# Two-layer modulated trunk with SSD and mLSTM mixers, fp32 weights

A Trainium2 kernel in Tile, and a series of changes to it. Each change is traced through the code, then its result is given.

The kernel carries 256 tokens of width 2048, held transposed in `xT`, through an SSD layer and an mLSTM layer, both modulated from `cond`, and through a final norm. A list `items` drives it: each weight tile is loaded by DMA into `raw`, split into F32R `hi` and `lo`, and multiplied into `pj` banks, with loads and splits running a few items ahead of the matmuls. Generators in `gens` are stepped by `run_bg`, once per weight half and further where `finish` or the last loop drains them, and emit the convolutions, gates and per-group work, using the four `ms` banks that `misc()` hands out. Python gates fix only the order in which instructions are emitted. The framework derives the semaphores from tile accesses, and a tile waits at its first write until one of its tag's slots is free.

## The inputs

The reference program's inputs, by name, type and shape:

~~~text
x: float32 [1, 256, 2048]
c: float32 [1, 2048]
norm_w: float32 [2, 2048]
ada_w: float32 [2, 2048, 6144]
ada_b: float32 [2, 6144]
ssd_w_in: float32 [1, 2048, 10304]
ssd_conv_w: float32 [1, 4, 6144]
ssd_conv_b: float32 [1, 6144]
ssd_dt_bias: float32 [1, 64]
ssd_a_log: float32 [1, 64]
ssd_d: float32 [1, 64]
ssd_norm_w: float32 [1, 4096]
ssd_w_out: float32 [1, 4096, 2048]
ml_w_in: float32 [1, 2048, 16400]
ml_conv_w: float32 [1, 4, 4096]
ml_conv_b: float32 [1, 4096]
ml_igate_b: float32 [1, 8]
ml_fgate_b: float32 [1, 8]
ml_norm_w: float32 [1, 4096]
ml_w_out: float32 [1, 4096, 2048]
final_norm_w: float32 [2048]
~~~

## The kernel

This version passes the check below.

~~~python
from contextlib import ExitStack
import concourse.bass as bass
import concourse.tile as tile
from concourse import mybir
from concourse.masks import make_identity
from concourse._compat import with_exitstack
F32 = mybir.dt.float32
F32R = mybir.dt.float32r
AF = mybir.ActivationFunctionType
ALU = mybir.AluOpType
P = 128
T = 256
D = 2048
KC = D // P
NG = 8
EPS = 1e-6
_VEC = [("c", 16), ("nw0", 16), ("nw1", 16), ("ab0", 48), ("ab1", 48), ("scw", 192), ("scb", 48),
        ("dsk", 32), ("snw", 32), ("mcw", 128), ("mcb", 32), ("mnw", 32), ("fnw", 16),
        ("dtb", 1), ("alog", 1), ("gb", 1)]
VOFF = {}
_o = 0
for _n, _w in _VEC:
    VOFF[_n] = (_o, _w)
    _o += _w
NV = _o
PRE = [("bc", 0), ("bc", 1), ("x", 0), ("x", 1), ("z", 0), ("z", 1), ("x", 2), ("z", 2)]
POST = [("dt", 0), ("z", 3, (0, 4)), ("x", 3, (0, 8)), ("op", (0, 1, 2), (0, 4)),
        ("bc", 2), ("z", 4, (1, 2)), ("x", 4, (1, 2)), ("bc", 3, (1, 2)), ("z", 5, (1, 4)), ("x", 5, (1, 4)),
        ("z", 6, (1, 3)), ("x", 6, (1, 3)), ("z", 7, (1, 3)), ("x", 7, (1, 3)),
        ("op", (3, 4, 5), (1, 6)), ("op", (6, 7))]
@with_exitstack
def trunk_kernel(ctx, tc, xt, vecs, ada, wdt, wss, wso, wgt, wml, wmo, outT):
    nc = tc.nc
    PS = bass.MemoryType.PSUM
    cp = ctx.enter_context(tc.tile_pool(name="cp", bufs=1))
    wp = ctx.enter_context(tc.tile_pool(name="wp", bufs=4))
    sp = ctx.enter_context(tc.tile_pool(name="sp", bufs=2))
    pj = ctx.enter_context(tc.tile_pool(name="pj", bufs=4, space=PS))
    pm = ctx.enter_context(tc.tile_pool(name="pm", bufs=4, space=PS))
    uid = [0]
    def nm(s):
        uid[0] += 1
        return f"{s}{uid[0]}"
    def misc():
        return pm.tile([P, 512], F32, tag="ms", name=nm("ms"))
    def act(out, in_, func, **kw):
        nc.scalar.activation(out, in_, func, **kw)
    def stt(out, a, s, b, op0, op1):
        nc.vector.scalar_tensor_tensor(out, a, s, b, op0, op1)
    V = cp.tile([P, NV], F32, tag="V", name="V")
    xT = cp.tile([P, KC, T], F32, tag="xT", name="xT")
    hT = cp.tile([P, KC, 2 * T], F32R, tag="hT", name="hT")
    ident = cp.tile([P, P], F32, tag="ident", name="ident")
    ones = cp.tile([P, P], F32, tag="ones", name="ones")
    mask = cp.tile([P, 384], F32, tag="mask", name="mask")
    nhalf = cp.tile([P, 2], F32, tag="nhalf", name="nhalf")
    cond = cp.tile([P, 16], F32, tag="cond", name="cond")
    mod = [cp.tile([P, 48], F32, tag=f"mod{i}", name=f"mod{i}") for i in range(2)]
    amul = [cp.tile([P, 16], F32, tag=f"am{i}", name=f"am{i}") for i in range(2)]
    def vec(n, i=0, w=1):
        o, _ = VOFF[n]
        return V[:, o + i:o + i + w]
    nc.sync.dma_start(V, vecs)
    for i in range(4):
        nc.sync.dma_start(xT[:, 4 * i:4 * i + 4, :], xt[:, 4 * i:4 * i + 4, :])
    make_identity(nc, ident)
    nc.vector.memset(ones, 1.0)
    nc.vector.memset(mask, 1.0)
    nc.vector.memset(nhalf, -0.5)
    for c0 in (0, 256):
        nc.gpsimd.affine_select(mask[:, c0:c0 + P], mask[:, c0:c0 + P], [[1, P]], ALU.is_ge, 0.0,
                                base=0, channel_multiplier=-1)
    tc0 = sp.tile([P, 16], F32, tag="tc0", name="tc0", bufs=1)
    act(tc0, vec("c", 0, 16), AF.Tanh, scale=0.5)
    stt(cond, tc0, 1.0, vec("c", 0, 16), ALU.add, ALU.mult)
    nc.vector.tensor_scalar(cond, cond, 0.5, None, ALU.mult)
    items = []
    class Unit:
        def __init__(self, kind, nblk, nk, ntile, actk, done, before=None, park=None):
            self.kind, self.nblk, self.nk, self.ntile = kind, nblk, nk, ntile
            self.actk, self.done, self.before = actk, done, before
            self.banks = None
            self.park = park
            self.ktot = nk * 2 * ntile
    def add_unit(unit, srcs):
        assert len(srcs) == unit.ntile
        for i, s in enumerate(srcs):
            items.append(dict(kind="w", src=s, unit=unit, ti=i))
    def ada_items(layer, cc):
        return [dict(kind="a", src=ada[layer, cc, q], layer=layer, cc=cc, q=q) for q in range(4)]
    gens = []
    class Bg:
        def __init__(self, g):
            self.g, self.over = g, False
        def step(self):
            if not self.over:
                try:
                    next(self.g)
                except StopIteration:
                    self.over = True
            return not self.over
    def spawn(g):
        b = Bg(g)
        gens.append(b)
        return b
    def run_bg():
        for b in list(gens):
            b.step()
            if b.over:
                gens.remove(b)
    def finish(bs):
        while not all(b.over for b in bs):
            run_bg()
    acc_tiles = {}
    def ada_work(it):
        layer, cc, q = it["layer"], it["cc"], it["q"]
        raw = it["raw"]
        if q == 0:
            acc_tiles[layer, cc] = sp.tile([P, 512], F32, tag="adaacc", name=nm("aacc"), bufs=1)
        acc = acc_tiles[layer, cc]
        for kk in range(4):
            k = 4 * q + kk
            if k == 0:
                nc.vector.tensor_scalar(acc, raw[0][:, 0:512], cond[:, 0:1], None, ALU.mult)
            else:
                stt(acc, raw[kk // 2][:, kk % 2 * 512:(kk % 2 + 1) * 512], cond[:, k:k + 1], acc, ALU.mult, ALU.add)
        if q == 3:
            ps = misc()
            for b in range(4):
                nc.tensor.transpose(ps[:, b * P:(b + 1) * P], acc[:, b * P:(b + 1) * P], ident)
            sm = sp.tile([P, 4], F32, tag="asum", name=nm("asum"))
            for b in range(4):
                act(ps[:, b * P:(b + 1) * P], ps[:, b * P:(b + 1) * P], AF.Copy, accum_out=sm[:, b:b + 1])
            m = mod[layer][:, 4 * cc:4 * cc + 4]
            nc.vector.tensor_tensor(m, sm, vec(f"ab{layer}", 4 * cc, 4), ALU.add)
            if 4 <= cc < 8:
                j = 4 * cc - 16
                stt(amul[layer][:, j:j + 4], m, 1.0, vec(f"nw{layer}", j, 4), ALU.add, ALU.mult)
    def load(it):
        it["raw"] = []
        for half in range(2):
            raw = wp.tile([P, 1024], F32, tag="raw", name=nm("raw"), bufs=6)
            nc.sync.dma_start(raw, it["src"][:, 1024 * half:1024 * (half + 1)])
            it["raw"].append(raw)
    def split(it, half):
        hi = wp.tile([P, 1024], F32R, tag="hi", name=nm("hi"))
        lo = wp.tile([P, 1024], F32R, tag="lo", name=nm("lo"))
        r = it["raw"][half]
        act(hi, r, AF.Copy)
        nc.vector.tensor_tensor(lo, r, hi.bitcast(F32), ALU.subtract)
        it[half] = (hi, lo)
    def mm(it, half):
        u = it["unit"]
        hi, lo = it.pop(half)
        fresh = half == 0 and (it["ti"] == 0 or u.park is not None)
        if fresh:
            if u.before and it["ti"] == 0:
                u.before()
            nb = 2 if u.kind == "tm" else (u.nblk + 1) // 2
            u.banks = [pj.tile([P, 512], F32, tag="pj", name=nm("pj")) for _ in range(nb)]
        nc_cols = 1024 // u.nk
        k0 = (it["ti"] * 2 + half) * u.nk
        if u.kind == "fm":
            for b in range(u.nblk):
                bank, off = u.banks[b // 2], (b % 2) * T
                for kk in range(u.nk):
                    k = k0 + kk
                    ah, al = u.actk(k)
                    w0 = kk * nc_cols + b * P
                    first = fresh and kk == 0 and b % 2 == 0
                    last = kk == u.nk - 1 and half == 1 and (u.park is not None or it["ti"] == u.ntile - 1)
                    o = bank[:, off:off + T]
                    nc.tensor.matmul(o, hi[:, w0:w0 + P], ah, start=first, stop=False, skip_group_check=True)
                    nc.tensor.matmul(o, hi[:, w0:w0 + P], al, start=False, stop=False, skip_group_check=True)
                    nc.tensor.matmul(o, lo[:, w0:w0 + P], ah, start=False, stop=last, skip_group_check=True)
        else:
            for kk in range(u.nk):
                k = k0 + kk
                ah, al = u.actk(k)
                wh, wl = hi[:, kk * 512:(kk + 1) * 512], lo[:, kk * 512:(kk + 1) * 512]
                for tb in range(2):
                    s = slice(tb * P, (tb + 1) * P)
                    o = u.banks[tb]
                    nc.tensor.matmul(o, ah[:, s], wh, start=(k == 0), stop=False)
                    nc.tensor.matmul(o, al[:, s], wh, start=False, stop=False)
                    nc.tensor.matmul(o, ah[:, s], wl, start=False, stop=(k == u.ktot - 1))
        if half == 0:
            return
        if u.park is not None:
            dst = u.park()
            for i, bk in enumerate(u.banks):
                if it["ti"] == 0:
                    act(dst[i], bk, AF.Copy)
                else:
                    nc.vector.tensor_tensor(dst[i], dst[i], bk, ALU.add)
            u.banks = dst
        if it["ti"] == u.ntile - 1:
            u.done(u.banks)
    def stat_to_bcast(v):
        r = sp.tile([P, 2], F32, tag="rs", name=nm("rs"))
        nc.gpsimd.tensor_tensor(r, v, nhalf, ALU.pow)
        return r
    def bcast(r):
        dg = sp.tile([P, T], F32, tag="gb", name=nm("dg"))
        for tb in range(2):
            nc.vector.tensor_scalar(dg[:, tb * P:(tb + 1) * P], ones, r[:, tb:tb + 1], None, ALU.mult)
        rb = misc()
        for tb in range(2):
            nc.tensor.transpose(rb[:, tb * P:(tb + 1) * P], dg[:, tb * P:(tb + 1) * P], ident)
        return rb[:, 0:T]
    def token_sq(u, outs):
        for tb in range(2):
            ps = misc()
            for b in range(4):
                nc.tensor.transpose(ps[:, b * P:(b + 1) * P], u[:, b, tb * P:(tb + 1) * P], ident)
            act(ps, ps, AF.Square, accum_out=outs[tb])
    class RowStat:
        def __init__(self):
            self.ss = sp.tile([P, 2, 4], F32, tag="xss", name=nm("xss"))
        def add(self, u):
            token_sq(xT[:, 4 * u:4 * u + 4, :], [self.ss[:, tb, u:u + 1] for tb in range(2)])
        def rstd(self):
            v = sp.tile([P, 2], F32, tag="vs", name=nm("vs"))
            nc.vector.tensor_reduce(v, self.ss, axis=mybir.AxisListType.X, op=ALU.add)
            nc.vector.tensor_scalar(v, v, 1.0 / D, EPS, ALU.mult, ALU.add)
            return bcast(stat_to_bcast(v))
    rb_sb = cp.tile([P, T], F32, tag="rbs", name="rbs")
    def make_h(layer, st):
        rb = st.rstd()
        nc.vector.tensor_copy(rb_sb, rb)
    def h_chunk(layer, k):
        tmp = sp.tile([P, T], F32, tag="t1", name=nm("htmp"), bufs=3)
        sh = mod[layer][:, k:k + 1]
        stt(tmp, xT[:, k, :], amul[layer][:, k:k + 1], rb_sb, ALU.mult, ALU.mult)
        act(hT[:, k, 0:T], tmp, AF.Identity, bias=sh)
        stt(hT[:, k, T:2 * T], tmp, sh, hT[:, k, 0:T].bitcast(F32), ALU.add, ALU.subtract)
    def h_act(k):
        return hT[:, k, 0:T], hT[:, k, T:2 * T]
    def softplus(x, out):
        w = sp.tile([P, 3, T], F32, tag="e6", name=nm("spw"))
        e, z, z2 = w[:, 0, :], w[:, 1, :], w[:, 2, :]
        stt(e, x, -1.0, x, ALU.mult, ALU.min)
        act(e, e, AF.Exp)
        nc.vector.tensor_scalar(z, e, 2.0, None, ALU.add)
        nc.vector.reciprocal(z, z)
        nc.vector.tensor_tensor(z, z, e, ALU.mult)
        nc.vector.tensor_tensor(z2, z, z, ALU.mult)
        nc.vector.tensor_scalar(e, z2, 2.0 / 15.0, None, ALU.mult)
        for n_ in (13, 11, 9, 7, 5, 3):
            stt(e, e, 2.0 / n_, z2, ALU.add, ALU.mult)
        stt(e, e, 2.0, z, ALU.add, ALU.mult)
        stt(out, x, 0.0, e, ALU.max, ALU.add)
    def silu2(bank, dest2):
        t = sp.tile([P, 2, T], F32, tag="th", name=nm("th"))
        act(t, bank, AF.Tanh, scale=0.5)
        stt(dest2, t, 1.0, bank, ALU.add, ALU.mult)
    def pair(bank):
        return bank.rearrange("p (b t) -> p b t", b=2)
    def gen_z(banks, dest):
        for i, bk in enumerate(banks):
            silu2(pair(bk), dest[:, 2 * i:2 * i + 2, :])
            yield
    def gen_conv(banks, wn, bn, blks, dest):
        for i, bk in enumerate(banks):
            for j in range(2):
                cb = blks[2 * i + j]
                src = bk[:, j * T:(j + 1) * T]
                d = dest[:, 2 * i + j, :]
                act(d, src, AF.Identity, scale=vec(wn, 4 * cb + 3), bias=vec(bn, cb))
                for s in (1, 2, 3):
                    stt(d[:, s:T], src[:, 0:T - s], vec(wn, 4 * cb + 3 - s), d[:, s:T], ALU.mult, ALU.add)
            yield
            silu2(dest[:, 2 * i:2 * i + 2, :], dest[:, 2 * i:2 * i + 2, :])
            yield
    def norm_write(w_, rb, nwt, nwi, y):
        for b in range(4):
            stt(w_[:, b, :], w_[:, b, :], nwt(nwi + b), rb, ALU.mult, ALU.mult)
        act(y[:, :, 0:T], w_, AF.Copy)
        nc.vector.tensor_tensor(y[:, :, T:2 * T], w_, y[:, :, 0:T].bitcast(F32), ALU.subtract)
    ytiles = {}
    def y_act(groups):
        def f(k):
            y = ytiles[groups[k // 4]]
            return y[:, k % 4, 0:T], y[:, k % 4, T:2 * T]
        return f
    def op_done(layer, u, st, last):
        def f(banks):
            for b in range(4):
                k = 4 * u + b
                src = banks[b // 2][:, (b % 2) * T:(b % 2 + 1) * T]
                stt(xT[:, k, :], src, mod[layer][:, 32 + k:33 + k], xT[:, k, :], ALU.mult, ALU.add)
            if last:
                st.add(u)
        return f
    held = {}
    def add_out_pass(layer, groups, st, last, waits, w_src, after=None):
        tag = (layer, groups[-1])
        for u in range(4):
            def before(u=u):
                if u == 0:
                    finish([held[layer, g] for g in groups])
            d = op_done(layer, u, st, last)
            def done(banks, d=d, u=u):
                d(banks)
                if u == 3:
                    passes.add(tag)
                    if after:
                        after()
            add_unit(Unit("fm", 4, 2, len(groups), y_act(groups), done, before), [w_src[g, u] for g in groups])
    passes = set()
    st0 = RowStat()
    for u in range(4):
        st0.add(u)
    make_h(0, st0)
    dtT = cp.tile([P, 2, 64], F32, tag="dtT", name="dtT")
    acT = cp.tile([P, 3, 64], F32, tag="acT", name="acT")
    acs = cp.tile([P, T], F32, tag="rowA", name="acs")
    dsk = cp.tile([P, 32], F32, tag="dskh", name="dskh")
    nc.vector.tensor_scalar(dsk, vec("dsk", 0, 32), 0.5, None, ALU.mult)
    cbm = {}
    xs_t, sz_t, z_done, x_done, cb_done = {}, {}, {}, {}, {}
    def dt_done(banks):
        def g():
            bk = banks[0][:, 0:T]
            rw = sp.tile([P, 4, T], F32, tag="a4", name="dtrow")
            dt, tmp = rw[:, 0, :], rw[:, 1, :]
            nc.vector.tensor_scalar(tmp, bk, vec("dtb"), None, ALU.add)
            softplus(tmp, dt)
            yield
            na = sp.tile([P, 1], F32, tag="na", name="na", bufs=1)
            act(na, vec("alog"), AF.Exp)
            nc.vector.tensor_scalar(na, na, -1.0, None, ALU.mult)
            nc.vector.tensor_scalar(tmp, dt, na, None, ALU.mult)
            for c in range(2):
                s = slice(c * P, (c + 1) * P)
                nc.vector.tensor_tensor_scan(acs[:, s], ones, tmp[:, s], 0.0, ALU.mult, ALU.add)
            cr = tmp[:, 0:P]
            nc.vector.tensor_scalar(cr, acs[:, 0:P], -1.0, acs[:, P - 1:P], ALU.mult, ALU.add)
            yield
            p1, p2 = misc(), misc()
            for c in range(2):
                nc.tensor.transpose(p1[:, c * P:(c + 1) * P], dt[:, c * P:(c + 1) * P], ident)
                nc.tensor.transpose(p2[:, c * P:(c + 1) * P], acs[:, c * P:(c + 1) * P], ident)
            nc.tensor.transpose(p2[:, 2 * P:3 * P], cr, ident)
            nc.vector.tensor_scalar(dtT, p1[:, 0:T].rearrange("p (c h) -> p c h", c=2)[:, :, 0:64],
                                    0.5, None, ALU.mult)
            nc.vector.tensor_copy(acT, p2[:, 0:384].rearrange("p (c h) -> p c h", c=3)[:, :, 0:64])
            yield
        held["dt"] = spawn(g())
    def bc_done(j):
        def f(banks):
            bc = sp.tile([P, 4, T], F32, tag="s4c", name=nm("bc"))
            def g():
                yield from gen_conv(banks, "scw", "scb", [32 + 2 * j, 33 + 2 * j, 40 + 2 * j, 41 + 2 * j], bc)
                for i in range(2):
                    ps = misc()
                    nc.tensor.matmul(ps[:, 0:T], bc[:, i, 0:P], bc[:, 2 + i, :], start=True, stop=True)
                    nc.tensor.matmul(ps[:, T:384], bc[:, i, P:T], bc[:, 2 + i, P:T], start=True, stop=True)
                    m = sp.tile([P, 384], F32, tag="cbm", name=nm("cbm"), bufs=4)
                    stt(m, ps[:, 0:384], 0.25, mask, ALU.mult, ALU.mult)
                    cbm[2 * j + i] = m
                    yield
            held["bc", j] = spawn(g())
        return f
    def xs_done(g):
        def f(banks):
            def conv():
                yield from gate_ok(lambda: g < 2 or held[0, g - 2].over)
                xs_t[g] = sp.tile([P, 4, T], F32, tag="s4b", name=nm("xs"))
                yield from gen_conv(banks, "scw", "scb", [4 * g + b for b in range(4)], xs_t[g])
            x_done[g] = spawn(conv())
            held[0, g] = spawn(gen_ssd(g))
        return f
    def z_fin(g):
        def f(banks):
            if banks[0].space == PS:
                sz_t[g] = sp.tile([P, 4, T], F32, tag="s4a", name=nm("sz"))
            else:
                i = [t for t in PRE].index(("z", g))
                sz_t[g] = atile[i // 2][:, 1024 * (i % 2):1024 * (i % 2 + 1)].rearrange("p (b t) -> p b t", b=4)
            z_done[g] = spawn(gen_z(banks, sz_t[g]))
        return f
    def gate_ok(cond_fn):
        while not cond_fn():
            yield
    decayed = set()
    def gen_ssd(g):
        acb, E = [None, None], [None, None]
        def rows(j):
            acb[j] = sp.tile([P, 4, T], F32, tag="a4", name=nm("acb"))
            h0 = 8 * g + 4 * j
            for h in range(4):
                nc.gpsimd.dma_start(acb[j][0:1, h, :], acs[h0 + h:h0 + h + 1, :])
            fl = acb[j].rearrange("p h t -> p (h t)")
            nc.gpsimd.partition_broadcast(fl, fl[0:1, :])
        def decay(j):
            e = E[j] = sp.tile([P, 4, 384], F32, tag="e6", name=nm("E"))
            for h in range(4):
                hh = 8 * g + 4 * j + h
                a = acb[j][:, h, :]
                act(e[:, h, 0:P], a[:, 0:P], AF.Relu, scale=-1.0, bias=acT[:, 0, hh:hh + 1])
                act(e[:, h, 256:384], a[:, P:T], AF.Relu, scale=-1.0, bias=acT[:, 1, hh:hh + 1])
                act(e[:, h, P:T], a[:, P:T], AF.Exp, bias=acT[:, 2, hh:hh + 1])
            dg = e.rearrange("p h (c t) -> p h c t", c=3)[:, :, 0:3:2, :]
            act(dg, dg, AF.Exp, scale=-1.0)
        yield from gate_ok(lambda: "dt" in held and held["dt"].over and (g == 0 or g - 1 in decayed))
        rows(0)
        rows(1)
        yield
        decay(0)
        yield
        yield from gate_ok(lambda: held["bc", g // 2].over and x_done[g].over)
        xs = xs_t[g]
        X = sp.tile([P, 2, 8, 64], F32, tag="s4c", name=nm("X"))
        for tb in range(2):
            ps = misc()
            for b in range(4):
                nc.tensor.transpose(ps[:, b * P:(b + 1) * P], xs[:, b, tb * P:(tb + 1) * P], ident)
            nc.vector.tensor_tensor(X[:, tb], ps.rearrange("p (h d) -> p h d", h=8),
                                    dtT[:, tb, 8 * g:8 * g + 8].unsqueeze(2).broadcast_to([P, 8, 64]), ALU.mult)
        yield
        for j in range(2):
            if j:
                decay(1)
                decayed.add(g)
                yield
            nc.vector.tensor_tensor(E[j], E[j], cbm[g].unsqueeze(1).broadcast_to([P, 4, 384]), ALU.mult)
            yield
            for b in range(2):
                ps = misc()
                for i in range(2):
                    h = 2 * b + i
                    o = ps[64 * i:64 * i + 64, :]
                    xh = 4 * j + h
                    nc.tensor.matmul(o[:, 0:T], X[:, 0, xh, :], E[j][:, h, 0:T], start=True, stop=False,
                                     skip_group_check=True)
                    nc.tensor.matmul(o[:, P:T], X[:, 1, xh, :], E[j][:, h, T:384], start=False, stop=True,
                                     skip_group_check=True)
                bb = 2 * j + b
                stt(xs[:, bb, :], xs[:, bb, :], dsk[:, 4 * g + bb:4 * g + bb + 1], ps[:, 0:T], ALU.mult, ALU.add)
                yield
        yield from gate_ok(lambda: g in z_done and z_done[g].over)
        sz = sz_t[g]
        nc.vector.tensor_tensor(xs, xs, sz, ALU.mult)
        yield
        v = sp.tile([P, 2], F32, tag="vs", name=nm("vs"))
        token_sq(xs, [v[:, tb:tb + 1] for tb in range(2)])
        nc.vector.tensor_scalar(v, v, 1.0 / 512, 4 * EPS, ALU.mult, ALU.add)
        r = stat_to_bcast(v)
        yield
        rb = bcast(r)
        yield
        if g in (3, 7):
            yield from gate_ok(lambda: (0, 2 if g == 3 else 5) in passes)
        ytiles[g] = wp.tile([P, 4, 2 * T], F32R, tag="y", name=nm("y"), bufs=4)
        norm_write(xs, rb, lambda i: vec("snw", i), 4 * g, ytiles[g])
        yield
    st1 = RowStat()
    def ssd_unit(tok, park=None):
        kind, n = tok
        if kind == "bc":
            u, done = n, bc_done(n)
        elif kind == "z":
            u, done = 4 + 2 * n, z_fin(n)
        else:
            u, done = 5 + 2 * n, xs_done(n)
        return Unit("fm", 4, 2, 4, h_act, done, park=park), [wss[u, q] for q in range(4)]
    def to_layer1():
        make_h(1, st1)
        for k in range(KC):
            h_chunk(1, k)
    atile = {}
    def parker(i):
        def f():
            if i // 2 not in atile:
                atile[i // 2] = wp.tile([P, 2048], F32, tag="y", name=nm("park"), bufs=4)
            o = 1024 * (i % 2)
            return [atile[i // 2][:, o + 512 * j:o + 512 * (j + 1)] for j in range(2)]
        return f
    pre = [ssd_unit(tok, parker(i)) for i, tok in enumerate(PRE)]
    for cc in range(4):
        items.extend(ada_items(0, cc + 4))
        items.extend(ada_items(0, cc))
        items.append(dict(kind="h", layer=0, ks=range(4 * cc, 4 * cc + 4)))
        for u, srcs in pre:
            items.append(dict(kind="w", src=srcs[cc], unit=u, ti=cc))
    n0 = len(items)
    exq = {0: [], 1: []}
    exq[0] = [a for cc in range(8, 12) for a in ada_items(0, cc)]
    exq[1] = [a for cc in range(8) for a in ada_items(1, cc)]
    npass = sum(1 for t in POST if t[0] == "op")
    ip = 0
    for tok in POST:
        n = len(items)
        if tok[0] == "dt":
            add_unit(Unit("fm", 1, 8, 1, h_act, dt_done), [wdt])
        elif tok[0] == "op":
            ip += 1
            add_out_pass(0, tok[1], st1, ip == npass, None, wso, after=to_layer1 if ip == npass else None)
        else:
            add_unit(*ssd_unit(tok[:2]))
        for q, cnt in tok[2:]:
            mine, exq[q] = exq[q][:cnt], exq[q][cnt:]
            new = items[n:]
            out, e = [], 0
            for i, it in enumerate(new):
                out.append(it)
                while e < len(mine) and (e + 1) * len(new) <= (i + 1) * len(mine):
                    out.append(mine[e])
                    e += 1
            items[n:] = out + mine[e:]
    assert not exq[0] and not exq[1], (len(exq[0]), len(exq[1]))
    def interleave(start, extra, upto=None):
        w = items[start:]
        n = len(w) if upto is None else upto
        out, e = [], 0
        for i, it in enumerate(w):
            out.append(it)
            while e < len(extra) and (e + 1) * n <= (i + 1) * len(extra):
                out.append(extra[e])
                e += 1
        out.extend(extra[e:])
        items[start:] = out
    m1 = len(items)
    eT = cp.tile([P, 2, 8], F32, tag="eT", name="eT")
    ncT = cp.tile([P, 2, 8], F32, tag="ncT", name="ncT")
    G = cp.tile([P, T], F32, tag="rowA", name="G")
    mnw = cp.tile([P, 32], F32, tag="mnwh", name="mnwh")
    nc.vector.tensor_scalar(mnw, vec("mnw", 0, 32), 0.5, None, ALU.mult)
    def gates_done(banks):
        def g():
            bk = banks[0][:, 0:T]
            rw = sp.tile([P, 4, T], F32, tag="a4", name="gaterow")
            xx, lf = rw[:, 0, :], rw[:, 1, :]
            ip = sp.tile([P, T], F32, tag="t1", name="ip", bufs=3)
            nc.vector.tensor_scalar(xx, bk, vec("gb"), None, ALU.add)
            nc.vector.memset(ip, 0.0)
            act(ip[0:8, :], xx[32:40, :], AF.Copy)
            yield
            nc.vector.tensor_scalar(xx, xx, -1.0, None, ALU.mult)
            softplus(xx, lf)
            yield
            nc.vector.tensor_scalar(lf, lf, -1.0, None, ALU.mult)
            for_scan = sp.tile([P, T], F32, tag="t1", name="onesr", bufs=3)
            nc.vector.memset(for_scan, 1.0)
            bc = xx
            nc.vector.tensor_tensor_scan(bc, for_scan, lf, 0.0, ALU.mult, ALU.add)
            nc.vector.tensor_tensor(ip, ip, bc, ALU.subtract)
            nc.vector.tensor_tensor_scan(G, ip, ip, 0.0, ALU.max, ALU.max)
            nc.vector.tensor_tensor(lf, bc, G, ALU.add)
            yield
            p1, p2 = misc(), misc()
            for c in range(2):
                nc.tensor.transpose(p1[:, c * P:(c + 1) * P], lf[:, c * P:(c + 1) * P], ident)
                nc.tensor.transpose(p2[:, c * P:(c + 1) * P], ip[:, c * P:(c + 1) * P], ident)
            act(eT, p1[:, 0:T].rearrange("p (c h) -> p c h", c=2)[:, :, 0:8], AF.Exp, scale=-1.0)
            nc.vector.tensor_scalar(ncT, p2[:, 0:T].rearrange("p (c h) -> p c h", c=2)[:, :, 0:8],
                                    -1.0, None, ALU.mult)
            yield
        held["gates"] = spawn(g())
    qk_t, v_t, to_t, zp_t = {}, {}, {}, {}
    qk_d, o_d, zp_d = {}, {}, {}
    def qk_done(h):
        def f(banks):
            qk_t[h] = sp.tile([P, 4, T], F32, tag="a4", name=nm("qk"))
            qk_d[h] = spawn(gen_conv(banks, "mcw", "mcb", [2 * h, 2 * h + 1, 16 + 2 * h, 17 + 2 * h], qk_t[h]))
            held[1, h] = spawn(gen_ml(h))
        return f
    def v_done(h):
        def f(banks):
            v_t[h] = sp.tile([P, 2, 512], F32, tag="s4c", name=nm("v"))
            for tb in range(2):
                act(v_t[h][:, tb, :], banks[tb], AF.Copy)
        return f
    def o_done(h):
        def f(banks):
            to_t[h] = sp.tile([P, 4, T], F32, tag="s4b", name=nm("to"))
            for i in range(2):
                act(to_t[h][:, 2 * i:2 * i + 2, :], pair(banks[i]), AF.Tanh, scale=0.5)
        return f
    def zp_done(h):
        def f(banks):
            zp_t[h] = sp.tile([P, 4, T], F32, tag="s4a", name=nm("zp"))
            zp_d[h] = spawn(gen_z(banks, zp_t[h]))
        return f
    def gen_ml(h):
        yield from gate_ok(lambda: held["gates"].over)
        Gb = sp.tile([P, T], F32, tag="gb", name=nm("Gb"))
        nc.gpsimd.dma_start(Gb[0:1, :], G[h:h + 1, :])
        nc.gpsimd.partition_broadcast(Gb, Gb[0:1, :])
        yield
        EP = sp.tile([P, 2, 384], F32, tag="e6", name=nm("EP"))
        e, pp = EP[:, 0, :], EP[:, 1, :]
        act(e[:, 0:P], Gb[:, 0:P], AF.Relu, bias=ncT[:, 0, h:h + 1])
        act(e[:, P:T], Gb[:, P:T], AF.Relu, bias=ncT[:, 0, h:h + 1])
        act(e[:, T:384], Gb[:, P:T], AF.Relu, bias=ncT[:, 1, h:h + 1])
        act(e, e, AF.Exp, scale=-1.0)
        stt(e, e, 1.0 / 64, mask, ALU.mult, ALU.mult)
        yield from gate_ok(lambda: qk_d[h].over)
        q, k = qk_t[h][:, 0:2, :], qk_t[h][:, 2:4, :]
        ps = misc()
        for c in range(2):
            nc.tensor.matmul(ps[:, 0:T], k[:, c, 0:P], q[:, c, :], start=(c == 0), stop=(c == 1))
        for c in range(2):
            nc.tensor.matmul(ps[:, T:384], k[:, c, P:T], q[:, c, P:T], start=(c == 0), stop=(c == 1))
        yield
        nc.vector.tensor_tensor(pp, ps[:, 0:384], e, ALU.mult)
        yield
        dps = misc()
        nc.tensor.transpose(dps[:, 0:P], pp[:, 0:P], ident)
        nc.tensor.transpose(dps[:, P:T], pp[:, P:T], ident)
        nc.tensor.transpose(dps[:, T:384], pp[:, T:384], ident)
        den = sp.tile([P, 2], F32, tag="den", name=nm("den"))
        act(dps[:, 0:P], dps[:, 0:P], AF.Copy, accum_out=den[:, 0:1])
        act(dps[:, P:384], dps[:, P:384], AF.Copy, accum_out=den[:, 1:2])
        stt(den, den, -1.0, den, ALU.mult, ALU.max)
        nc.vector.tensor_tensor(den, den, eT[:, :, h], ALU.max)
        nc.vector.reciprocal(den, den)
        yield
        yield from gate_ok(lambda: h in v_t and h in to_t)
        v, to = v_t[h], to_t[h]
        for b in range(4):
            ps = misc()
            nc.tensor.matmul(ps[:, 0:T], v[:, 0, b * P:(b + 1) * P], pp[:, 0:T], start=True, stop=False,
                             skip_group_check=True)
            nc.tensor.matmul(ps[:, P:T], v[:, 1, b * P:(b + 1) * P], pp[:, T:384], start=False, stop=True,
                             skip_group_check=True)
            stt(to[:, b, :], to[:, b, :], 1.0, ps[:, 0:T], ALU.add, ALU.mult)
            yield
        ss = sp.tile([P, 2], F32, tag="ss2", name=nm("ss2"))
        token_sq(to, [ss[:, tb:tb + 1] for tb in range(2)])
        yield
        v2 = sp.tile([P, 2], F32, tag="vs", name=nm("vs"))
        r2 = sp.tile([P, 2], F32, tag="r2", name=nm("r2"))
        nc.vector.tensor_tensor(r2, den, den, ALU.mult)
        stt(v2, ss, 1.0 / 512, r2, ALU.mult, ALU.mult)
        nc.vector.tensor_scalar(v2, v2, 4 * EPS, None, ALU.add)
        r = stat_to_bcast(v2)
        nc.vector.tensor_tensor(r, r, den, ALU.mult)
        yield
        rb = bcast(r)
        yield
        yield from gate_ok(lambda: h in zp_d and zp_d[h].over)
        zp = zp_t[h]
        nc.vector.tensor_tensor(to, to, zp, ALU.mult)
        yield
        if h in (3, 7):
            yield from gate_ok(lambda: (1, h - 1 if h == 3 else 5) in passes)
        ytiles[h] = wp.tile([P, 4, 2 * T], F32R, tag="y", name=nm("y"), bufs=4)
        norm_write(to, rb, lambda i: mnw[:, i:i + 1], 4 * h, ytiles[h])
        yield
    def ml_unit(u, kind, done):
        add_unit(Unit(kind, 4, 2, 4, h_act, done), [wml[u, q] for q in range(4)])
    st2 = RowStat()
    add_unit(Unit("fm", 1, 8, 1, h_act, gates_done), [wgt])
    for h in range(NG):
        ml_unit(4 * h, "fm", qk_done(h))
        ml_unit(4 * h + 1, "tm", v_done(h))
        ml_unit(4 * h + 2, "fm", o_done(h))
        ml_unit(4 * h + 3, "fm", zp_done(h))
        if h == 3:
            add_out_pass(1, (0, 1, 2), st2, False, None, wmo)
    add_out_pass(1, (3, 4, 5), st2, False, None, wmo)
    def final():
        rb = st2.rstd()
        nc.vector.tensor_copy(rb_sb, rb)
        for i in range(4):
            o = sp.tile([P, 4, T], F32, tag=("s4a", "s4b")[i % 2], name=nm("o"))
            for b in range(4):
                k = 4 * i + b
                stt(o[:, b, :], xT[:, k, :], vec("fnw", k), rb_sb, ALU.mult, ALU.mult)
            nc.sync.dma_start(outT[:, 4 * i:4 * i + 4, :], o)
    add_out_pass(1, (6, 7), st2, True, None, wmo, after=final)
    interleave(m1, [a for cc in range(8, 12) for a in ada_items(1, cc)], upto=40)
    halves = []
    for n, it in enumerate(items):
        if it["kind"] == "w":
            halves.append((n, 0))
            halves.append((n, 1))
        else:
            halves.append((n, None))
    LOOK_LOAD, LOOK_SPLIT = 3, 3
    loads = [it for it in items if it["kind"] != "h"]
    for n, it in enumerate(loads):
        it["ln"] = n
    nload = [0]
    def prep(j):
        n, half = halves[j]
        it = items[n]
        if it["kind"] == "h":
            for k in it["ks"]:
                h_chunk(it["layer"], k)
            return
        while nload[0] < min(len(loads), it["ln"] + LOOK_LOAD):
            load(loads[nload[0]])
            nload[0] += 1
        if it["kind"] == "a":
            ada_work(it)
        else:
            split(it, half)
    done_prep = 0
    for j in range(len(halves)):
        n, half = halves[j]
        look = j
        cnt = 0
        while look + 1 < len(halves) and cnt < LOOK_SPLIT:
            look += 1
            if items[halves[look][0]]["kind"] == "w":
                cnt += 1
        while done_prep <= look:
            prep(done_prep)
            done_prep += 1
        if items[n]["kind"] != "w":
            continue
        run_bg()
        mm(items[n], half)
    while gens:
        run_bg()
def _tiles(w, cols, nk):
    import numpy as np
    k, n = w.shape[0], len(cols) * P
    a = np.empty((k, n), w.dtype)
    for i, c in enumerate(cols):
        a[:, i * P:(i + 1) * P] = w[:, c:c + P]
    a = a.reshape(k // (nk * P), nk, P, n)
    return np.ascontiguousarray(a.transpose(0, 2, 1, 3)).reshape(k // (nk * P), P, nk * n)
def _layout(i):
    import numpy as np
    f = lambda v: np.asarray(v)
    pk = lambda v: f(v).reshape(-1, P).T
    vecs = np.zeros((P, NV), np.float32)
    def put(n, a):
        o, w = VOFF[n]
        vecs[:a.shape[0], o:o + w] = a
    put("c", pk(i["c"]))
    for l in range(2):
        put(f"nw{l}", pk(f(i["norm_w"])[l]))
        put(f"ab{l}", pk(f(i["ada_b"])[l]))
    cw = lambda w: f(w).reshape(4, -1, P).transpose(2, 1, 0).reshape(P, -1)
    put("scw", cw(f(i["ssd_conv_w"])[0]))
    put("scb", pk(f(i["ssd_conv_b"])[0]))
    put("dsk", pk(np.repeat(f(i["ssd_d"])[0], 64)))
    put("snw", pk(f(i["ssd_norm_w"])[0]))
    put("mcw", cw(f(i["ml_conv_w"])[0]))
    put("mcb", pk(f(i["ml_conv_b"])[0]))
    put("mnw", pk(f(i["ml_norm_w"])[0]))
    put("fnw", pk(f(i["final_norm_w"])))
    put("dtb", f(i["ssd_dt_bias"])[0].reshape(64, 1))
    put("alog", f(i["ssd_a_log"])[0].reshape(64, 1))
    o = VOFF["gb"][0]
    vecs[0:8, o] = f(i["ml_fgate_b"])[0]
    vecs[32:40, o] = f(i["ml_igate_b"])[0]
    xt = np.ascontiguousarray(f(i["x"])[0].T.reshape(KC, P, T).transpose(1, 0, 2))
    aw = f(i["ada_w"])
    ada = np.ascontiguousarray(aw.reshape(2, 4, 4, P, 12, 512).transpose(0, 4, 1, 3, 2, 5)).reshape(2, 12, 4, P, 2048)
    ws = f(i["ssd_w_in"])[0]
    wdt = np.zeros((P, 16, P), np.float32)
    wdt[:, :, 0:64] = ws[:, 10240:10304].reshape(16, P, 64).transpose(1, 0, 2)
    su = [[8192 + 128 * (2 * j + a) for a in range(2)] + [9216 + 128 * (2 * j + a) for a in range(2)]
          for j in range(4)]
    for g in range(8):
        su.append([512 * g + 128 * b for b in range(4)])
        su.append([4096 + 512 * g + 128 * b for b in range(4)])
    wss = np.stack([_tiles(ws, u, 4) for u in su])
    wm = f(i["ml_w_in"])[0]
    mu = []
    for h in range(8):
        mu.append([256 * h, 256 * h + 128, 2048 + 256 * h, 2048 + 256 * h + 128])
        for base in (4096, 8192, 12288):
            mu.append([base + 512 * h + 128 * b for b in range(4)])
    wml = np.stack([_tiles(wm, u, 4) for u in mu])
    wgt = np.zeros((P, 16, P), np.float32)
    wgt[:, :, 32:40] = wm[:, 16384:16392].reshape(16, P, 8).transpose(1, 0, 2)
    wgt[:, :, 0:8] = wm[:, 16392:16400].reshape(16, P, 8).transpose(1, 0, 2)
    ou = [[512 * u + 128 * b for b in range(4)] for u in range(4)]
    outw = lambda w: np.stack([_tiles(w, u, 4) for u in ou], axis=1)
    return {"xt": xt, "vecs": vecs, "ada": ada, "wdt": wdt.reshape(P, 2048), "wss": wss,
            "wso": outw(f(i["ssd_w_out"])[0]), "wgt": wgt.reshape(P, 2048), "wml": wml,
            "wmo": outw(f(i["ml_w_out"])[0])}
_ORDER = ["xt", "vecs", "ada", "wdt", "wss", "wso", "wgt", "wml", "wmo"]
def kernel(**inputs):
    import numpy as np
    import concourse.bacc as bacc
    from concourse.bass_utils import run_bass_kernel_spmd
    arrays = {f"in_{k}": v for k, v in _layout(inputs).items()}
    nc = bacc.Bacc("TRN2", target_bir_lowering=False, num_devices=1)
    args = [nc.dram_tensor(f"in_{k}", arrays[f"in_{k}"].shape, F32, kind="ExternalInput").ap() for k in _ORDER]
    out = nc.dram_tensor("outT", (P, KC, T), F32, kind="ExternalOutput").ap()
    with tile.TileContext(nc) as tc:
        trunk_kernel(tc, *args, out)
    r = run_bass_kernel_spmd(nc, [arrays], core_ids=[0])
    o = r.results[0]["outT"]
    return np.ascontiguousarray(o.transpose(1, 0, 2).reshape(D, T).T).reshape(1, T, D)
~~~

## The check

Each version is built for the chip and then run in the instruction-level simulator with its race detector on. The run must end, and the outputs must be finite and agree with the reference within bounds. A version can fail by a data race (a PSUM bank conflict among them), a semaphore race, a deadlock, NaN or inf, wrong values, a read of memory that it has not written, or a refusal by the build. The simulator fills memory that was never written with NaN and refuses most reads of bytes that still belong to an earlier tile. Tile gives a tile its slot at its first write; tiles of one tag take their slots in the order in which the code first writes them, while other ready work may be reordered; a deadlock over slots is found when the kernel is built.

## Change 1, to the kernel above

~~~diff
--- before.py
+++ after.py
@@ -356,7 +356,7 @@
                     ps = misc()
                     nc.tensor.matmul(ps[:, 0:T], bc[:, i, 0:P], bc[:, 2 + i, :], start=True, stop=True)
                     nc.tensor.matmul(ps[:, T:384], bc[:, i, P:T], bc[:, 2 + i, P:T], start=True, stop=True)
-                    m = sp.tile([P, 384], F32, tag="cbm", name=nm("cbm"), bufs=4)
+                    m = sp.tile([P, 384], F32, tag="cbm", name=nm("cbm"), bufs=3)
                     stt(m, ps[:, 0:384], 0.25, mask, ALU.mult, ALU.mult)
                     cbm[2 * j + i] = m
                     yield
~~~

The change lowers `bufs` from 4 to 3 for the `cbm` tag, the masked `bc` products that each group's `gen_ssd` reads. Two things are to be checked: whether the fourth `cbm` tile's first write waits only on reads of an earlier one that can be issued without that write, and whether the `ms` banks left while its `ps` is held are enough for those reads to be reached.

In the last `PRE` round `bc_done(0)` and `bc_done(1)` emit `stt(m, ps[:, 0:384], 0.25, mask, ALU.mult, ALU.mult)` four times. `dt` comes later in `items`, and `gen_ssd(0)` waits for `held["dt"].over`, so the fourth write stands before both reads of `cbm[0]` and waits for them. Those reads multiply `E[0]` and `E[1]`. They need `acs`, `acT`, the `a4` rows and two `e6` slots, and `E[1]` takes the softplus tile's slot. None of this reads `cbm[3]`, which belongs to `gen_ssd(3)`.

The waiting `ps` keeps one of four `ms` banks. Of the other three, `dt_done` needs two at once, `p1` and `p2`, which the copies into `dtT` and `acT` release. Other `misc()` tiles there are released by their own reads.

Later writes find their reads already emitted. `("bc", 2)` follows a pass whose `before` finishes groups 0 to 2, and group 3 reads `cbm[3]` by the end of that pass. Group 4's second multiply precedes the write of `cbm[7]` by four steps.

Verdict: it passes the check.

Result: the version passed the check.

## Change 2, to the kernel above

~~~diff
--- before.py
+++ after.py
@@ -24,6 +24,7 @@
     _o += _w
 NV = _o
 PRE = [("bc", 0), ("bc", 1), ("x", 0), ("x", 1), ("z", 0), ("z", 1), ("x", 2), ("z", 2)]
+PE_SC = True
 POST = [("dt", 0), ("z", 3, (0, 4)), ("x", 3, (0, 8)), ("op", (0, 1, 2), (0, 4)),
         ("bc", 2), ("z", 4, (1, 2)), ("x", 4, (1, 2)), ("bc", 3, (1, 2)), ("z", 5, (1, 4)), ("x", 5, (1, 4)),
         ("z", 6, (1, 3)), ("x", 6, (1, 3)), ("z", 7, (1, 3)), ("x", 7, (1, 3)),
@@ -277,6 +278,13 @@
             stt(w_[:, b, :], w_[:, b, :], nwt(nwi + b), rb, ALU.mult, ALU.mult)
         act(y[:, :, 0:T], w_, AF.Copy)
         nc.vector.tensor_tensor(y[:, :, T:2 * T], w_, y[:, :, 0:T].bitcast(F32), ALU.subtract)
+    def sq_sums(u, sqt):
+        act(sqt, u, AF.Square)
+        nc.vector.tensor_tensor(sqt[:, 0:2, :], sqt[:, 0:2, :], sqt[:, 2:4, :], ALU.add)
+        nc.vector.tensor_tensor(sqt[:, 0, :], sqt[:, 0, :], sqt[:, 1, :], ALU.add)
+    def sq_mm(sqt, ps):
+        for tb in range(2):
+            nc.tensor.matmul(ps[:, tb:tb + 1], sqt[:, 0, tb * P:(tb + 1) * P], ones[:, 0:1], start=True, stop=True)
     ytiles = {}
     def y_act(groups):
         def f(k):
@@ -289,8 +297,8 @@
                 k = 4 * u + b
                 src = banks[b // 2][:, (b % 2) * T:(b % 2 + 1) * T]
                 stt(xT[:, k, :], src, mod[layer][:, 32 + k:33 + k], xT[:, k, :], ALU.mult, ALU.add)
-            if last:
-                st.add(u)
+                if last:
+                    st.add(k)
         return f
     held = {}
     def add_out_pass(layer, groups, st, last, waits, w_src, after=None):
@@ -627,13 +635,15 @@
                              skip_group_check=True)
             stt(to[:, b, :], to[:, b, :], 1.0, ps[:, 0:T], ALU.add, ALU.mult)
             yield
-        ss = sp.tile([P, 2], F32, tag="ss2", name=nm("ss2"))
-        token_sq(to, [ss[:, tb:tb + 1] for tb in range(2)])
-        yield
+        sqt = sp.tile([P, 4, T], F32, tag="e6", name=nm("sq"))
+        sq_sums(to, sqt)
+        yield
+        ps = misc()
+        sq_mm(sqt, ps)
         v2 = sp.tile([P, 2], F32, tag="vs", name=nm("vs"))
         r2 = sp.tile([P, 2], F32, tag="r2", name=nm("r2"))
         nc.vector.tensor_tensor(r2, den, den, ALU.mult)
-        stt(v2, ss, 1.0 / 512, r2, ALU.mult, ALU.mult)
+        stt(v2, ps[:, 0:2], 1.0 / 512, r2, ALU.mult, ALU.mult)
         nc.vector.tensor_scalar(v2, v2, 4 * EPS, None, ALU.add)
         r = stat_to_bcast(v2)
         nc.vector.tensor_tensor(r, r, den, ALU.mult)
~~~

The change replaces the transposes of `token_sq` in `gen_ml` by squares summed in `sqt` and one-column matmuls against `ones`, and moves `st.add` into the block loop of `op_done`. Two things are to be checked: whether every index passed to `st.add` selects the intended columns of `xT` and `ss`, and whether both columns of `ps` hold complete sums when `v2` is computed.

`op_done` sets `k = 4 * u + b` with `u` and `b` each running from 0 to 3, so `st.add(k)` receives 0 to 15. `RowStat.add` takes its argument as a group of four chunks: it slices `xT[:, 4 * u:4 * u + 4, :]`, and `xT` has `KC` = 16 chunks. `last` first holds in layer 0's pass over groups 6 and 7. Unit 0 passes 0, 1, 2 and 3, whose slices end at 4, 8, 12 and 16. Unit 1 begins with `k` = 4 and asks for chunks 16 to 19, beyond the tile, so the build stops at that `st.add(k)`.

The four accepted calls hide a second fault: `st.add(1)` measures chunks 4 to 7 before unit 1 updates them. Only a run would show those wrong values, and the slice is met first.

In `sq_mm` each column is one complete matmul over 128 partitions. The second `start=True` clears written-bits and leaves column 0's data, so both sums hold. `gen_ml` belongs to layer 1, which is traced after the failing call.

Verdict: the build refuses it.

Result: the version was refused by the build.

~~~text
IndexError: slice (Some(16), Some(20), None) for dimension 1 is out of range [0, 16] for [128, 16, 256]
  line 199, in mm: u.done(u.banks)
  line 312, in done: d(banks)
  line 301, in f: st.add(k)
  line 222, in add: token_sq(xT[:, 4 * u:4 * u + 4, :], [self.ss[:, tb, u:u + 1] for tb in range(2)])
~~~

## Change 3, to the kernel above

~~~diff
--- before.py
+++ after.py
@@ -116,26 +116,27 @@
         layer, cc, q = it["layer"], it["cc"], it["q"]
         raw = it["raw"]
         if q == 0:
-            acc_tiles[layer, cc] = sp.tile([P, 512], F32, tag="adaacc", name=nm("aacc"), bufs=1)
+            acc_tiles[layer, cc] = sp.tile([P, 1024], F32, tag="adaacc", name=nm("aacc"), bufs=1)
         acc = acc_tiles[layer, cc]
-        for kk in range(4):
-            k = 4 * q + kk
+        for kk in range(2):
+            k = 2 * q + kk
             if k == 0:
-                nc.vector.tensor_scalar(acc, raw[0][:, 0:512], cond[:, 0:1], None, ALU.mult)
+                nc.vector.tensor_scalar(acc, raw[0], cond[:, 0:1], None, ALU.mult)
             else:
-                stt(acc, raw[kk // 2][:, kk % 2 * 512:(kk % 2 + 1) * 512], cond[:, k:k + 1], acc, ALU.mult, ALU.add)
-        if q == 3:
-            ps = misc()
-            for b in range(4):
-                nc.tensor.transpose(ps[:, b * P:(b + 1) * P], acc[:, b * P:(b + 1) * P], ident)
-            sm = sp.tile([P, 4], F32, tag="asum", name=nm("asum"))
-            for b in range(4):
-                act(ps[:, b * P:(b + 1) * P], ps[:, b * P:(b + 1) * P], AF.Copy, accum_out=sm[:, b:b + 1])
-            m = mod[layer][:, 4 * cc:4 * cc + 4]
-            nc.vector.tensor_tensor(m, sm, vec(f"ab{layer}", 4 * cc, 4), ALU.add)
-            if 4 <= cc < 8:
-                j = 4 * cc - 16
-                stt(amul[layer][:, j:j + 4], m, 1.0, vec(f"nw{layer}", j, 4), ALU.add, ALU.mult)
+                stt(acc, raw[kk], cond[:, k:k + 1], acc, ALU.mult, ALU.add)
+        if q == 7:
+            sm = sp.tile([P, 8], F32, tag="asum", name=nm("asum"))
+            for j in range(2):
+                ps = misc()
+                for b in range(4):
+                    sl = slice(b * P, (b + 1) * P)
+                    nc.tensor.transpose(ps[:, sl], acc[:, j * 512 + b * P:j * 512 + (b + 1) * P], ident)
+                    act(ps[:, sl], ps[:, sl], AF.Copy, accum_out=sm[:, 4 * j + b:4 * j + b + 1])
+                o = (4 * cc + 16 * j) if cc < 4 else (32 + 8 * (cc - 4) + 4 * j)
+                m = mod[layer][:, o:o + 4]
+                nc.vector.tensor_tensor(m, sm[:, 4 * j:4 * j + 4], vec(f"ab{layer}", o, 4), ALU.add)
+                if j and cc < 4:
+                    stt(amul[layer][:, 4 * cc:4 * cc + 4], m, 1.0, vec(f"nw{layer}", 4 * cc, 4), ALU.add, ALU.mult)
     def load(it):
         it["raw"] = []
         for half in range(2):
@@ -262,19 +263,23 @@
             yield
     def gen_conv(banks, wn, bn, blks, dest):
         for i, bk in enumerate(banks):
+            d = dest[:, 2 * i:2 * i + 2, :]
+            src = pair(bk)
             for j in range(2):
                 cb = blks[2 * i + j]
-                src = bk[:, j * T:(j + 1) * T]
-                d = dest[:, 2 * i + j, :]
-                act(d, src, AF.Identity, scale=vec(wn, 4 * cb + 3), bias=vec(bn, cb))
-                for s in (1, 2, 3):
-                    stt(d[:, s:T], src[:, 0:T - s], vec(wn, 4 * cb + 3 - s), d[:, s:T], ALU.mult, ALU.add)
-            yield
-            silu2(dest[:, 2 * i:2 * i + 2, :], dest[:, 2 * i:2 * i + 2, :])
+                act(d[:, j, :], src[:, j, :], AF.Identity, scale=vec(wn, 4 * cb + 3), bias=vec(bn, cb))
+            for s in (1, 2, 3):
+                t = sp.tile([P, 2, T], F32, tag="th", name=nm("cv"))
+                for j in range(2):
+                    act(t[:, j, s:T], src[:, j, 0:T - s], AF.Copy, scale=vec(wn, 4 * blks[2 * i + j] + 3 - s))
+                nc.vector.tensor_tensor(d[:, :, s:T], d[:, :, s:T], t[:, :, s:T], ALU.add)
+            yield
+            silu2(d, d)
             yield
     def norm_write(w_, rb, nwt, nwi, y):
         for b in range(4):
-            stt(w_[:, b, :], w_[:, b, :], nwt(nwi + b), rb, ALU.mult, ALU.mult)
+            act(w_[:, b, :], w_[:, b, :], AF.Copy, scale=nwt(nwi + b))
+        nc.vector.tensor_tensor(w_, w_, rb.unsqueeze(1).broadcast_to([P, 4, T]), ALU.mult)
         act(y[:, :, 0:T], w_, AF.Copy)
         nc.vector.tensor_tensor(y[:, :, T:2 * T], w_, y[:, :, 0:T].bitcast(F32), ALU.subtract)
     ytiles = {}
~~~

The change rewrites `ada_work` for 1024-column accumulators finished at `q == 7`, and splits the fused steps of `gen_conv` and `norm_write` into scaled copies followed by adds in the first and a multiply in the second. Two things are to be checked: whether `ada_items` and the layout of `ada` supply the `q` range and column order that `ada_work` indexes, and whether each `th` tile in `gen_conv` is written wherever the following add reads it.

`ada_items` builds four items with `for q in range(4)`, and `_layout` packs each as four chunks of 512 columns. `if q == 7:` is never true, so `mod` and `amul` stay unwritten, which is a fault of its own. In `gen_conv` both `j` write `t[:, j, s:T]` and the add reads `t[:, :, s:T]`, so that place holds.

Space is settled by the build, before any run. `cp` holds `hT` at 32 KiB, `xT` at 16 and about 9.3 of smaller tiles. `wp` holds `raw` at 6 × 4, `hi` and `lo` at 4 × 4 each and `y` at 4 × 8, 88 in all. The Trainium skill's page "SBUF — State Buffer" gives about 208 KiB usable per partition, which leaves `sp` about 62.7.

`sp` needs 12 for `e6`, 8 each for `s4a`, `s4b`, `s4c` and `a4`, 6 for `cbm`, 4 for `th`, 3 for `t1`, 2 for `gb`, and 4 for `adaacc`, whose `[P, 1024]` doubles its former 2. That is 63 KiB before the small statistics tiles, so the pool cannot be placed.

Verdict: the build refuses it.

Result: the version was refused by the build.

~~~text
ValueError: Not enough space for pool "sp" with 63.46875 kb per partition, max_allocated=0 in MemoryType.SB. There was 62.53125 kb per partition left
  Pool allocated at kernel.py:37
  line 795, in kernel: trunk_kernel(tc, *args, out)
~~~

## Change 4, to the kernel above

~~~diff
--- before.py
+++ after.py
@@ -607,12 +607,11 @@
         nc.vector.tensor_tensor(pp, ps[:, 0:384], e, ALU.mult)
         yield
         dps = misc()
-        nc.tensor.transpose(dps[:, 0:P], pp[:, 0:P], ident)
-        nc.tensor.transpose(dps[:, P:T], pp[:, P:T], ident)
-        nc.tensor.transpose(dps[:, T:384], pp[:, T:384], ident)
+        nc.tensor.matmul(dps[:, 0:1], pp[:, 0:P], ones[:, 0:1], start=True, stop=True)
+        nc.tensor.matmul(dps[:, 1:2], pp[:, P:T], ones[:, 0:1], start=True, stop=False)
+        nc.tensor.matmul(dps[:, 1:2], pp[:, T:384], ones[:, 0:1], start=False, stop=True)
         den = sp.tile([P, 2], F32, tag="den", name=nm("den"))
-        act(dps[:, 0:P], dps[:, 0:P], AF.Copy, accum_out=den[:, 0:1])
-        act(dps[:, P:384], dps[:, P:384], AF.Copy, accum_out=den[:, 1:2])
+        nc.vector.tensor_copy(den, dps[:, 0:2])
         stt(den, den, -1.0, den, ALU.mult, ALU.max)
         nc.vector.tensor_tensor(den, den, eT[:, :, h], ALU.max)
         nc.vector.reciprocal(den, den)
~~~

The change computes `den` in `gen_ml` with three one-column matmuls of `pp` against `ones`, in place of transposes and accumulating copies. Two things are to be checked: whether the `start` flags of the three matmuls sharing the `dps` bank leave column 0 intact and column 1 the sum of both its parts, and whether each matmul sums `pp` over the same axis as the transposed copies did.

Each of the three matmuls writes 128 partitions of one `dps` bank. The Trainium skill's page "PSUM — Partial Sum Buffer" states that a first-flag matmul clears the bank's written-bits but not its data, that a matmul without the flag adds where the bit is set, and that matmuls complete in program order. The framework keeps matmuls into one bank of a tile in queue order, without a wait between them, so the three stay in the order written. The first one finishes column 0. The second clears the bits, overwrites column 1 and sets its bit; column 0 keeps its data, and no later matmul names it. The third has `start=False`, finds column 1's bit set and adds. `nc.vector.tensor_copy(den, dps[:, 0:2])` depends on these writes and reads only those columns.

A transpose of `pp[:, 0:P]` put each column of `pp` on a partition, and `accum_out` summed along the free axis, that is over the partitions of `pp`. The matmul contracts those same partitions against `ones[:, 0:1]`, which is 1.0 throughout. Column 1 formerly summed `dps[:, P:384]`, the transposes of `pp[:, P:T]` and `pp[:, T:384]`; the second and third matmuls add the same two parts.

Verdict: it passes the check.

Result: the version passed the check.

## Change 5, to the kernel above

~~~diff
--- before.py
+++ after.py
@@ -478,12 +478,15 @@
             return [atile[i // 2][:, o + 512 * j:o + 512 * (j + 1)] for j in range(2)]
         return f
     pre = [ssd_unit(tok, parker(i)) for i, tok in enumerate(PRE)]
+    def sh_sc(cc):
+        return ada_items(0, cc + 4) + ada_items(0, cc)
+    items.extend(sh_sc(0))
     for cc in range(4):
-        items.extend(ada_items(0, cc + 4))
-        items.extend(ada_items(0, cc))
         items.append(dict(kind="h", layer=0, ks=range(4 * cc, 4 * cc + 4)))
-        for u, srcs in pre:
+        nxt = sh_sc(cc + 1) if cc < 3 else []
+        for i, (u, srcs) in enumerate(pre):
             items.append(dict(kind="w", src=srcs[cc], unit=u, ti=cc))
+            items.extend(nxt[i * 8 // len(pre):(i + 1) * 8 // len(pre)])
     n0 = len(items)
     exq = {0: [], 1: []}
     exq[0] = [a for cc in range(8, 12) for a in ada_items(0, cc)]
~~~

The change issues the first layer-0 `ada` items up front and spreads each later set of eight among the preceding chunk's weight items. Two things are to be checked: whether every `mod` and `amul` column that `h_chunk` reads is written before its `h` item is prepared, and whether the `raw` and `adaacc` slots are released in the order in which the interleaved items claim them.

`h_chunk(0, k)` reads column `k` of `mod[0]` and of `amul[0]`. `ada_work` for index `cc` writes `mod` columns 4cc to 4cc + 3, and for index `cc + 4` it also writes the same columns of `amul`, since `j = 4 * cc - 16`. So `sh_sc(cc)` fills all the `mod` and `amul` columns that the `h` item with `ks=range(4 * cc, 4 * cc + 4)` reads. Set 0 stands before the loop. `pre` has eight units, so `nxt[i * 8 // len(pre):(i + 1) * 8 // len(pre)]` puts one `ada` item after each weight item, the eighth just ahead of the next `h` item. `prep` walks `halves` in list order, so all eight are emitted before that `h_chunk`.

`adaacc` has one slot. No `ada` item of another index falls between the four of one index, so the transposes at `q == 3` are emitted before the next `q == 0` write. `raw` has six slots and a load takes two. `prep` keeps its own item and two further ones loaded, six tiles. The furthest load reuses the slots of the item just before, whose `ada_work` or two splits are already emitted.

Verdict: it passes the check.

Result: the version passed the check.

## Change 6, to the kernel above

~~~diff
--- before.py
+++ after.py
@@ -274,7 +274,8 @@
             yield
     def norm_write(w_, rb, nwt, nwi, y):
         for b in range(4):
-            stt(w_[:, b, :], w_[:, b, :], nwt(nwi + b), rb, ALU.mult, ALU.mult)
+            act(w_[:, b, :], w_[:, b, :], AF.Copy, scale=nwt(nwi + b))
+        nc.vector.tensor_tensor(w_, w_, rb.unsqueeze(1).broadcast_to([P, 4, T]), ALU.mult)
         act(y[:, :, 0:T], w_, AF.Copy)
         nc.vector.tensor_tensor(y[:, :, T:2 * T], w_, y[:, :, 0:T].bitcast(F32), ALU.subtract)
     ytiles = {}
@@ -285,10 +286,12 @@
         return f
     def op_done(layer, u, st, last):
         def f(banks):
-            for b in range(4):
-                k = 4 * u + b
-                src = banks[b // 2][:, (b % 2) * T:(b % 2 + 1) * T]
-                stt(xT[:, k, :], src, mod[layer][:, 32 + k:33 + k], xT[:, k, :], ALU.mult, ALU.add)
+            for i in range(2):
+                t = sp.tile([P, 2, T], F32, tag="th", name=nm("og"), bufs=3)
+                k = 4 * u + 2 * i
+                for j in range(2):
+                    act(t[:, j, :], banks[i][:, j * T:(j + 1) * T], AF.Copy, scale=mod[layer][:, 32 + k + j:33 + k + j])
+                nc.vector.tensor_tensor(xT[:, k:k + 2, :], xT[:, k:k + 2, :], t, ALU.add)
             if last:
                 st.add(u)
         return f
~~~

The change splits the fused multiplies of `norm_write` and `op_done` into scaled copies on the scalar engine followed by wider vector operations, with a `th` tile in `op_done`. Two things are to be checked: whether the `bufs=3` request for tag `th` is compatible with the other requests for that tag in `sp`, and whether each half of `t` pairs its bank half with the right `mod` and `xT` columns.

`sp` is opened with `bufs=2`, and `silu2` requests `t = sp.tile([P, 2, T], F32, tag="th", name=nm("th"))` without a count, so tag `th` has two slots. Tiles of one tag in a pool share one set of slots, which has a single count. `silu2` is traced first: `gen_conv` calls it, and the first `op` pass opens with `finish([held[layer, g] for g in groups])`, which needs the convolutions of groups 0 to 2 to be over. When unit 0 of that pass ends, `u.done(u.banks)` reaches `op_done`, and its loop at `i` = 0 requests `tag="th", name=nm("og"), bufs=3`. Three contradicts the two already fixed for the tag, so the build refuses that call before `t` is written.

The indexing is right. With `k = 4 * u + 2 * i`, half `j` of bank `i` is block 2i + j. It takes `mod` column 32 + k + j and lands in `t[:, j, :]`, which is added to chunk k + j of `xT`. `norm_write` forms the same product in two steps. Neither is reached by a run.

Verdict: the build refuses it.

Result: the version was refused by the build.

~~~text
AssertionError: In a pool, same tags must have the same bufs, align_bytes and offset, but bufs 3 != 2 or align_bytes 32 != 32 or offset None != None for th
  line 719, in trunk_kernel: mm(items[n], half)
  line 198, in mm: u.done(u.banks)
  line 307, in done: d(banks)
  line 290, in f: t = sp.tile([P, 2, T], F32, tag="th", name=nm("og"), bufs=3)
~~~

## Change 7, to the kernel above

~~~diff
--- before.py
+++ after.py
@@ -416,8 +416,8 @@
             ps = misc()
             for b in range(4):
                 nc.tensor.transpose(ps[:, b * P:(b + 1) * P], xs[:, b, tb * P:(tb + 1) * P], ident)
-            nc.vector.tensor_tensor(X[:, tb], ps.rearrange("p (h d) -> p h d", h=8),
-                                    dtT[:, tb, 8 * g:8 * g + 8].unsqueeze(2).broadcast_to([P, 8, 64]), ALU.mult)
+            for h in range(8):
+                act(X[:, tb, h, :], ps[:, 64 * h:64 * h + 64], AF.Copy, scale=dtT[:, tb, 8 * g + h:8 * g + h + 1])
         yield
         for j in range(2):
             if j:
@@ -426,19 +426,19 @@
                 yield
             nc.vector.tensor_tensor(E[j], E[j], cbm[g].unsqueeze(1).broadcast_to([P, 4, 384]), ALU.mult)
             yield
+            ps = misc()
+            for h in range(4):
+                o = ps[64 * (h % 2):64 * (h % 2) + 64, T * (h // 2):T * (h // 2) + T]
+                xh = 4 * j + h
+                nc.tensor.matmul(o, X[:, 0, xh, :], E[j][:, h, 0:T], start=True, stop=False, skip_group_check=True)
+                nc.tensor.matmul(o[:, P:T], X[:, 1, xh, :], E[j][:, h, T:384], start=False, stop=True,
+                                 skip_group_check=True)
             for b in range(2):
-                ps = misc()
-                for i in range(2):
-                    h = 2 * b + i
-                    o = ps[64 * i:64 * i + 64, :]
-                    xh = 4 * j + h
-                    nc.tensor.matmul(o[:, 0:T], X[:, 0, xh, :], E[j][:, h, 0:T], start=True, stop=False,
-                                     skip_group_check=True)
-                    nc.tensor.matmul(o[:, P:T], X[:, 1, xh, :], E[j][:, h, T:384], start=False, stop=True,
-                                     skip_group_check=True)
                 bb = 2 * j + b
-                stt(xs[:, bb, :], xs[:, bb, :], dsk[:, 4 * g + bb:4 * g + bb + 1], ps[:, 0:T], ALU.mult, ALU.add)
-                yield
+                act(xs[:, bb, :], xs[:, bb, :], AF.Copy, scale=dsk[:, 4 * g + bb:4 * g + bb + 1])
+            yield
+            nc.vector.tensor_tensor(xs[:, 2 * j:2 * j + 2, :], xs[:, 2 * j:2 * j + 2, :], pair(ps), ALU.add)
+            yield
         yield from gate_ok(lambda: g in z_done and z_done[g].over)
         sz = sz_t[g]
         nc.vector.tensor_tensor(xs, xs, sz, ALU.mult)
~~~

The change scales `X` and `xs` by scalar-engine copies and gathers four heads' outputs in one `ps` bank, added to `xs` in one operation. Two things are to be checked: whether each `start=True` matmul leaves the sums of heads already in that bank correct, and whether `pair(ps)` lines up each head's partitions and columns with its block of `xs`.

Head `h` writes `ps[64 * (h % 2):64 * (h % 2) + 64, T * (h // 2):T * (h // 2) + T]`, which is two quadrants and 256 columns. The Trainium skill's page "PSUM — Partial Sum Buffer" states that a first-flag matmul clears written-bits, not data, over the bank on the quadrants it writes, and that matmuls complete in program order. The framework keeps matmuls into one bank of a tile in queue order, without a wait between them, so the eight matmuls stay in the order written. Heads 0 and 1 use different quadrants. Head 2 clears the bits under head 0 and head 3 those under head 1, but both matmuls of heads 0 and 1 come earlier and their data stay. Within a head the second matmul has `start=False` and adds into `o[:, P:T]`, whose bits the first has just set.

`pair(ps)` views columns b·256 to b·256 + 255 as block `b`. There, partitions 0 to 63 hold head 2b and 64 to 127 head 2b + 1, as in the per-block banks, and `xs[:, 2 * j:2 * j + 2, :]` begins at block 2j. Four heads fill all 128 × 512 elements. Each block of `xs` is scaled by its own `dsk` column before the add, and the transposes into `X` read `xs` before that scaling.

Verdict: it passes the check.

Result: the version passed the check.
